# A change to a kernel

A Trainium2 kernel in Tile. Each change is traced through the code before it is run; then its result is given, and at the end why.

## The inputs

From the reference program:

~~~python
D_MODEL = 1024
BATCH = 1
SEQ = 256
DEPTH = 2
GRID_W = 64
CTX_LEN = 256
MLA_HEADS = 8
MLA_NOPE = 64
MLA_ROPE = 32
MLA_QK = MLA_NOPE + MLA_ROPE
MLA_V = 64
Q_LORA = 256
KV_LORA = 128
GQA_HEADS = 8
GQA_KV_HEADS = 2
GQA_GROUP = GQA_HEADS // GQA_KV_HEADS
GQA_HD = 64
N_EXPERTS = 16
N_GROUPS = 4
EXPERTS_PER_GROUP = N_EXPERTS // N_GROUPS
TOP_K = 2
FF_EXPERT = 512
FF_SHARED = 512
ROPE_THETA = 10000.0
EPS = 1e-6
Q_BLOCK = 128
IN_SIZES = (Q_LORA, KV_LORA, MLA_ROPE, GQA_HEADS * GQA_HD, GQA_KV_HEADS * GQA_HD, GQA_KV_HEADS * GQA_HD, 2 * D_MODEL)
IN_COLS = Q_LORA + KV_LORA + MLA_ROPE + GQA_HEADS * GQA_HD + 2 * GQA_KV_HEADS * GQA_HD + 2 * D_MODEL
kernel_name = 'hybrid_mla_gqa_grouped_moe_dit_block'
_drawn_inputs = setup_inputs
def setup_inputs(seed: int = 0) -> dict:
    key = jax.random.key(seed)
    ks = jax.random.split(key, 32)
    f32 = jnp.float32
    def nrm(k, shape, fan_in, mult=1.0):
        return jax.random.normal(k, shape, f32) * (mult * fan_in ** -0.5)
    def gain(k, shape):
        return 1.0 + 0.02 * jax.random.normal(k, shape, f32)
    L = DEPTH
    return {
        'x': jax.random.normal(ks[0], (BATCH, SEQ, D_MODEL), f32),
        'c': jax.random.normal(ks[1], (BATCH, D_MODEL), f32),
        'ctx': jax.random.normal(ks[2], (BATCH, CTX_LEN, D_MODEL), f32),
        'c_ctx': jax.random.normal(ks[3], (D_MODEL,), f32),
        'w_mod': nrm(ks[4], (L, D_MODEL, 6 * D_MODEL), D_MODEL, 0.5),
        'b_mod': 0.02 * jax.random.normal(ks[5], (L, 6 * D_MODEL), f32),
        'g_attn': gain(ks[6], (L, D_MODEL)),
        'g_ffn': gain(ks[7], (L, D_MODEL)),
        'w_in': nrm(ks[8], (L, D_MODEL, IN_COLS), D_MODEL),
        'g_cq': gain(ks[9], (L, Q_LORA)),
        'w_uq': nrm(ks[10], (L, Q_LORA, MLA_HEADS * MLA_QK), Q_LORA),
        'g_ckv': gain(ks[11], (L, KV_LORA)),
        'w_ukv': nrm(ks[12], (L, KV_LORA, MLA_HEADS * (MLA_NOPE + MLA_V)), KV_LORA),
        'g_qa': gain(ks[13], (L, MLA_QK)),
        'g_ka': gain(ks[14], (L, MLA_QK)),
        'g_qb': gain(ks[15], (L, GQA_HD)),
        'g_kb': gain(ks[16], (L, GQA_HD)),
        'w_oa': nrm(ks[17], (L, MLA_HEADS * MLA_V, D_MODEL), MLA_HEADS * MLA_V),
        'w_ob': nrm(ks[18], (L, GQA_HEADS * GQA_HD, D_MODEL), GQA_HEADS * GQA_HD),
        'w_out': nrm(ks[19], (L, D_MODEL, D_MODEL), D_MODEL),
        'w_router': nrm(ks[20], (D_MODEL, N_EXPERTS), D_MODEL),
        'b_router': 0.01 * jax.random.normal(ks[21], (N_EXPERTS,), f32),
        'w_e_gate': nrm(ks[22], (L, N_EXPERTS, D_MODEL, FF_EXPERT), D_MODEL),
        'w_e_up': nrm(ks[23], (L, N_EXPERTS, D_MODEL, FF_EXPERT), D_MODEL),
        'w_e_down': nrm(ks[24], (L, N_EXPERTS, FF_EXPERT, D_MODEL), FF_EXPERT),
        'w_s_gate': nrm(ks[25], (L, D_MODEL, FF_SHARED), D_MODEL),
        'w_s_up': nrm(ks[26], (L, D_MODEL, FF_SHARED), D_MODEL),
        'w_s_down': nrm(ks[27], (L, FF_SHARED, D_MODEL), FF_SHARED),
    }
def setup_inputs(seed=0):
    import zlib
    import numpy as np
    out = dict(_drawn_inputs(seed))
    spreads = {}
    factors = {'g_attn': 8.0,
     'g_cq': 8.0,
     'g_ckv': 8.0,
     'g_qa': 8.0,
     'g_ka': 8.0,
     'g_qb': 8.0,
     'g_kb': 8.0}
    for name, (base, spread) in spreads.items():
        noise = np.random.default_rng([zlib.crc32(name.encode()), seed]).standard_normal(out[name].shape)
        drawn = base * np.exp(spread * noise) if base else spread * noise
        out[name] = jnp.asarray(drawn.astype(out[name].dtype))
    for name, factor in factors.items():
        out[name] = (out[name] * factor).astype(out[name].dtype)
    return out
~~~

## The kernel

This version passes the check below. Parts that the changes do not touch are left out, as marked.

~~~python
import math
from collections import deque
from contextlib import ExitStack, contextmanager, nullcontext
from itertools import islice
import numpy as np
import concourse.bass as bass
import concourse.tile as tile
from concourse import mybir
from concourse.masks import make_identity
F32 = mybir.dt.float32
F32R = mybir.dt.float32r
I32 = mybir.dt.int32
# ... lines 13 to 16 left out
P = 128
D = 1024
KC = D // P
SEQ = 256
CTXN = 256
DEPTH = 2
GRID_W = 64
NH = 8
NOPE = 64
ROPE = 32
QK = NOPE + ROPE
HD = 64
KVL = 128
NE = 16
NG = 4
EPG = NE // NG
FF = 512
EPS = 1e-6
SCALE_A = QK ** -0.5
# ... lines 36 to 41 stand in the diff
E_AHEAD = 1
FILL_B = ([(0, 2), (0, 3), (0, 4), (0, 5)], [(1, 2), (1, 3), (1, 4), (1, 5)])
FILL_D = ([(1, 0), (1, 1)], [])
CONV = (-1, 0, 1, 2)
# ... lines 46 to 52 stand in the diff
SG = (4, 2)
HIA = (5, 5)
RAW2 = (3, 1)
EVERY = 5
GQ_AT = 10
STAT = 3
RAW3 = (4, 10, 0)
# ... lines 60 to 62 left out
CH = 2048
class Stream:
    def __init__(self, tc, raw, parts=(), size=CH, every=0):
        self.nc, self.size = tc.nc, size
        self.rp = deque(p for p, n in raw for _ in range(n))
        self.sp = [p for p, n in parts for _ in range(n)]
        self.ns = 0
        self.every = every
    def buf(self):
        self.rp.rotate(-1)
        p = self.rp[-1]
        return p if isinstance(p, bass.AP) else p.tile([P, CH], F32, tag="raw", name="raw")
    def further(self, *bufs):
        self.rp.extend(bufs)
    def raw(self, src, kc, n):
        v = self.buf()[:, :kc * n]
        self.nc.sync.dma_start(out=v, in_=src)
        return v.rearrange("p (k n) -> p k n", k=kc)
    def parts(self, n):
        hp, lp = self.sp[self.ns % len(self.sp)]
        self.ns += 1
        return (hp.tile([P, self.size], F32R, tag="hi", name="hi")[:, :n],
                lp.tile([P, self.size], F32R, tag="lo", name="lo")[:, :n])
    def load(self, src, kc, n):
        return self.convert(self.raw(src, kc, n), kc, n)
    def pieces(self, v, kc, n, order=lambda i: nullcontext()):
        nc = self.nc
        st = min(kc, self.size // n)
        for k0 in range(0, kc, st):
            h, lo = (a.rearrange("p (k n) -> p k n", k=st) for a in self.parts(st * n))
            with order(k0 // st):
                nc.scalar.copy(out=h, in_=v[:, k0:k0 + st])
                eng = nc.gpsimd if self.every and self.ns % self.every == 0 else nc.vector
                eng.tensor_tensor(out=lo, in0=v[:, k0:k0 + st], in1=h.bitcast(F32), op=ALU.subtract)
            yield [(h[:, k], lo[:, k]) for k in range(st)]
    def convert(self, *a):
        return [w for ws in self.pieces(*a) for w in ws]
    def feed(self, srcs, ahead=0):
        def made():
            for src in srcs:
                yield from self.pieces(self.raw(src, 4, 512), 4, 512)
        gen, row = made(), deque()
        while True:
            row.extend(islice(gen, 1 + ahead - len(row)))
            if not row:
                return
            yield row.popleft()
def build(tc, I, out, dbg=None):
    nc = tc.nc
    es = ExitStack()
    def pool(st, name, bufs=1, **kw):
        if kw.get("space") is None:
            kw["reuse_waits"] = "tile"
        return st.enter_context(tc.tile_pool(name=name, bufs=bufs, **kw))
    cp = pool(es, "consts")
    dp = pool(es, "dram", space=bass.MemoryType.DRAM)
    ps = pool(es, "ps", 2, space=PSUM)
    pq = pool(es, "pq", 3, space=PSUM)
    pt = pool(es, "pt", 2, space=PSUM)
    pm = pool(es, "pm", 1, space=PSUM)
# ... lines 123 to 134 left out
    def tr_bank(name="tr"):
        return pt.tile([P, 512], F32, tag="tr", name=name)
    def f(ap):
        return ap.bitcast(F32)
    def ct(shape, name, dt=F32):
        return cp.tile([P] + list(shape), dt, name=name)
    ident = ct([P], "ident")
    make_identity(nc, ident)
    neghalf = ct([32], "neghalf")
    nc.vector.memset(neghalf, -0.5)
    rope = ct([2, 192], "rope")
    nc.gpsimd.dma_start(out=rope, in_=I["rope_tab"].rearrange("(t p) c -> p t c", p=P))
    tri = ct([P], "tri")
# ... lines 148 to 150 left out
    ones = ct([P], "ones")
    nc.vector.memset(ones, 1.0)
    iota_e = ct([NE], "iota_e")
    nc.gpsimd.iota(iota_e, pattern=[[1, NE]], base=0, channel_multiplier=0, allow_small_or_imprecise_dtypes=True)
    iota_p = ct([1], "iota_p")
    nc.gpsimd.iota(iota_p, pattern=[[0, 1]], base=0, channel_multiplier=1, allow_small_or_imprecise_dtypes=True)
    iota_r = ct([P], "iota_r")
    nc.gpsimd.iota(iota_r, pattern=[[1, P]], base=0, channel_multiplier=0, allow_small_or_imprecise_dtypes=True)
    half = ct([NE], "half")
    nc.gpsimd.iota(half, pattern=[[0, NE // 2], [64, 2]], base=0, channel_multiplier=0,
                   allow_small_or_imprecise_dtypes=True)
    starts = ct([NB + 1], "starts")
# ... lines 163 to 201 stand in the diff
    frows = dp.tile([TL[0], D], F32, name="frows")
    yrows = dp.tile([2 * TL[0], D], F32, name="yrows")
    NBLK = [1 + -(-(TL[l] - SLOTS[l]) // FURTHER[l]) for l in range(DEPTH)]
    tabd = [dp.tile([NBLK[0] - 1, NE, P, 3], I32, name="tabd0"),
# ... lines 206 to 212 stand in the diff
    def mm3(o, ah, al, bh, bl, start, stop):
        nc.tensor.matmul(o, ah, bh, start=start, stop=False)
        nc.tensor.matmul(o, ah, bl, start=False, stop=False)
        nc.tensor.matmul(o, al, bh, start=False, stop=stop)
    def split(h, lo, src):
        return (nc.scalar.copy(out=h, in_=src),
                TT(out=lo, in0=src, in1=f(h), op=ALU.subtract))
    @contextmanager
    def queued(*ins):
        with ExitStack() as st:
            for i in ins:
                st.enter_context(tc.issue_after(i.ins))
            yield
# ... lines 226 to 235 stand in the diff
            for c, x in ((0, t * P - NOROW), (2, t * P + r_ * TL[0] - NOROW)):
                nc.gpsimd.tensor_scalar(out=pay[:, r_, t, c:c + 1], in0=iota_p, scalar1=float(x), scalar2=None,
                                        op0=ALU.add)
    modA, modB = {}, {}
    mrow = [dp.tile([4, 2, D], F32, name=f"mrow{l}") for l in range(DEPTH)]
    def put_row(l, v, src, ss):
# ... lines 242 to 244 left out
    def get_row(dst, l, v, s, eng=nc.sync):
        eng.dma_start(out=dst, in_=mrow[l][v, s:s + 1].to_broadcast([P, D]))
    ffnA, ffnB = ct([KC], "ffnA"), ct([KC], "ffnB")
    def put_cols(dst, src, q):
        tb = tr_bank()
        for c in range(2):
            nc.tensor.transpose(tb[:, c * P:(c + 1) * P], src[:, c * P:(c + 1) * P], ident)
# ... lines 252 to 257 left out
            TS(out=o, in0=src, scalar1=A_, scalar2=B_, op0=ALU.mult, op1=ALU.add)
    def mod_piece(stm, l, i):
        box = []
        def step(k2):
            if k2 == 0:
                box.append(pm.tile([P, 256], F32, tag="md", name="md"))
# ... lines 264 to 273 stand in the diff
                for j in range(4):
                    nc.tensor.matmul(box[0][32 * j:32 * j + 32, :], cs32[:, l, k, :], w[:, kk, 256 * j:256 * j + 256],
                                     start=k == 0, stop=k == KC - 1, tile_position=(0, 32 * j))
            if k2 == KC // 2 - 1:
                dst = modsb[:, i] if i < 2 else box[1]
                TT(out=dst, in0=box[0], in1=dst, op=ALU.add)
                if i == 4:
                    a2 = sp.tile([P, 256], F32, tag="a2", name="a2", bufs=1)
                    nc.vector.scalar_tensor_tensor(out=a2, in0=dst, scalar=1.0, in1=gfr,
                                                   op0=ALU.add, op1=ALU.mult)
                if l == DEPTH - 1 and i in (3, 4):
                    put_cols(ffnA if i == 4 else ffnB, a2 if i == 4 else dst, 2 * l)
                elif i >= 2:
                    put_row(l, {2: 0, 4: 1, 3: 2, 5: 3}[i], a2 if i == 4 else dst, (0,) if l == DEPTH - 1 else (0, 1))
        return [lambda k2=k2: step(k2) for k2 in range(KC // 2)]
    def mod_half(stm, hf):
        md = pm.tile([P, 2, 256], F32, tag="md", name="md")
        for i in range(2):
            for k0 in (0, 4):
                w = stm.raw(I["w_mod"][0, i, 2 * hf + k0 // 4], 4, 512)
                for kk in range(4):
                    k = k0 + kk
                    for j in range(2):
                        o = 64 * hf + 32 * j
                        last_ = nc.tensor.matmul(md[o:o + 32, i], cs32[:, 0, k, :], w[:, kk, 256 * j:256 * j + 256],
                                                 start=k == 0, stop=k == KC - 1, tile_position=(0, o))
        r = slice(64 * hf, 64 * hf + 64)
        TT(out=modsb[r], in0=md[r], in1=modsb[r], op=ALU.add)
        return last_
    def mod_cols(l, hfs=(0, 1)):
        if l not in modA:
            modA[l], modB[l] = ct([2, KC], f"modA{l}"), ct([2, KC], f"modB{l}")
        js = slice(2 * hfs[0], 2 * hfs[-1] + 2)
        tb = tr_bank()
        for i in range(2):
            for c in range(2):
                o = (2 * i + c) * P
                nc.tensor.transpose(tb[:, o:o + P], modsb[:, i, P * c:P * c + P], ident)
        v = tb.rearrange("p (i c j q) -> p i j c q", i=2, c=2, j=4)
        g, A, B = (a.rearrange("p s (j c) -> p s j c", j=4)[:, :, js]
                   for a in (gcol(l, 16, 8).unsqueeze(1), modA[l], modB[l]))
        for s in range(2):
            nc.vector.tensor_copy(B[:, s], v[:, 0, js, :, 2 * l + s])
            nc.vector.scalar_tensor_tensor(out=A[:, s], in0=v[:, 1, js, :, 2 * l + s], scalar=1.0, in1=g[:, 0],
# ... lines 318 to 320 left out
    def clear_rows(p_):
        z = p_.tile([P, 256], F32, tag="zero", name="zero", bufs=1)
        nc.gpsimd.memset(z, 0.0)
        v = yrows.rearrange("(n p) d -> p n d", p=P)
        for c in range(4):
            nc.sync.dma_start(out=v[:, :, 256 * c:256 * c + 256], in_=z.unsqueeze(1).to_broadcast([P, 2 * TL[0] // P, 256]))
    rst = ct([4, 2], "rst")
    def row_stat(t, jk):
        for c in range(2):
            ACT(jk, xs[:, t, 512 * c:512 * c + 512], AF.Square, accum_out=rst[:, t, c:c + 1])
        TT(out=rst[:, t, 0:1], in0=rst[:, t, 0:1], in1=rst[:, t, 1:2], op=ALU.add)
        return rstd_of(rst[:, t, 0:1], rst[:, t, 0:1], D)
# ... lines 333 to 340 stand in the diff
        Q0 = 4 - NTQ
        T = NTQ * P
        qc = Q0 * P
        strs = (0,) if last else (0, 1)
        les = ExitStack()
        if l == 0:
            load_gq(0)
        gqa, gka = gq[:, 0:QK], gq[:, QK:2 * QK]
        gqb, gkb = gq[:, 2 * QK:2 * QK + HD], gq[:, 2 * QK + HD:]
        hc_es = ExitStack()
        hc = pool(hc_es, f"hc{l}")
        def h_tile(name, shape=(512,), dt=F32):
            n = int(np.prod(shape))
            t = hc.tile([P, 512], dt, tag="H", name=name, bufs=HB[l])[:, :n]
# ... lines 355 to 358 left out
        def c_tile(name, dt=F32):
            return hc.tile([P, 512], dt, tag="C", name=name, bufs=6)
        def hs(shape, name):
            return hc.tile([P] + list(shape), F32, name=f"{name}{l}")
        sg_es = ExitStack()
        if last:
# ... lines 365 to 375 stand in the diff
        def norm(t):
            xn = []
            for c in range(2):
                xn.append(h_tile(f"xn{t}{c}"))
                TS(out=xn[c], in0=xs[:, t, 512 * c:512 * c + 512], scalar1=rst[:, t, 0:1], scalar2=None,
                   op0=ALU.mult)
            return xn
        def turned_rows(t, xn, c):
            s_ = stream_of(t)
            tb = tr_bank()
            for k in range(4):
                nc.tensor.transpose(tb[:, k * P:(k + 1) * P], xn[c][:, k * P:(k + 1) * P], ident)
            hr = c_tile("hr")
# ... lines 389 to 392 left out
            return split(hh[:, 4 * c:4 * c + 4, t * P:(t + 1) * P], hl[:, 4 * c:4 * c + 4, t * P:(t + 1) * P],
                         hr.rearrange("p (k q) -> p k q", k=4))
        if l:
            for t in range(4):
                if t not in stat:
                    stat[t] = row_stat(t, c_tile("jk"))
                with queued(*tail[t - 1][1:]) if t else nullcontext():
# ... lines 400 to 403 left out
        def in_part(k0, c0, n):
            o = D * c0 + k0 * P * n
            return I["w_in"][l, o:o + 4 * P * n].rearrange("(p f) -> p f", p=P)
        def w_half(k0, c0, n, order=lambda i: nullcontext()):
            return stA.convert(stA.raw(in_part(k0, c0, n), 4, n), 4, n, order)
        def proj(c0, n, tiles, evac, order=lambda i: nullcontext()):
            ws = [w for k0 in (0, 4) for w in w_half(k0, c0, n, lambda i: order(k0 // 2 + i))]
            for t in tiles:
                pb = mm_bank()
                for k in range(KC):
                    mm3(pb[:, :n], hh[:, k, t * P:(t + 1) * P], hl[:, k, t * P:(t + 1) * P],
                        *ws[k], k == 0, k == KC - 1)
# ... lines 416 to 422 left out
        def headnorm(src, dst):
            a, d = src.shape[1:]
            sq = hc.tile([P, 512], F32, tag="sq", name="sq", bufs=1)[:, :a * d].rearrange("p (a d) -> p a d", a=a)
            GT(out=sq, in0=src, in1=src, op=ALU.mult)
            nc.vector.tensor_reduce(out=dst, in_=sq, axis=AX.X, op=ALU.add)
        def rope_apply(x, tabc, tabs):
            nh, w = x.shape[1:]
            hw = w // 4
            m = hc.tile([P, 512], F32, tag="rp", name="rp", bufs=1)[:, :nh * w].rearrange("p (h w) -> p h w", h=nh)
            m2 = hc.tile([P, 512], F32, tag="rp2", name="rp2", bufs=1)[:, :nh * w].rearrange("p (h w) -> p h w", h=nh)
            GT(out=m, in0=x, in1=tabc.unsqueeze(1).to_broadcast([P, nh, w]), op=ALU.mult)
            for a in range(2):
                for b in range(2):
                    d0 = a * 2 * hw + b * hw
                    s0 = a * 2 * hw + (1 - b) * hw
                    TT(out=m2[:, :, d0:d0 + hw], in0=x[:, :, s0:s0 + hw],
                       in1=tabs[:, d0:d0 + hw].unsqueeze(1).to_broadcast([P, nh, hw]), op=ALU.mult)
            TT(out=x, in0=m, in1=m2, op=ALU.add)
        def fold(g, off, w, name):
# ... lines 442 to 444 left out
            GT(out=c, in0=rope[:, :, off:off + w], in1=g.unsqueeze(1).to_broadcast([P, 2, w]), op=ALU.mult)
            for a in range(2):
                for b in range(2):
                    d0 = a * 2 * hw + b * hw
                    s0 = a * 2 * hw + (1 - b) * hw
                    GT(out=s[:, :, d0:d0 + hw], in0=rope[:, :, off + w + d0:off + w + d0 + hw],
                       in1=g[:, s0:s0 + hw].unsqueeze(1).to_broadcast([P, 2, hw]), op=ALU.mult)
            return c, s
        with queued(*stat.values()):
            tqa = fold(gqa[:, NOPE:], 0, ROPE, "tqa")
            tka = fold(gka[:, NOPE:], 0, ROPE, "tka")
            tqb = fold(gqb, 64, HD, "tqb")
            tkb = fold(gkb, 64, HD, "tkb")
        gkk = hs([QK], "gkk")
# ... lines 459 to 462 left out
        def ev1(t, pb):
            nc.scalar.copy(out=tok1[t][:, 0:384], in_=pb[:, 0:384])
            nc.vector.tensor_copy(kr[:, t], pb[:, 384:416])
            jk = c_tile("jk")
            ACT(jk[:, :256], pb[:, 0:256], AF.Square, accum_out=ss1[:, t:t + 1])
            ACT(jk[:, 256:384], pb[:, 256:384], AF.Square, accum_out=ss1[:, 4 + t:5 + t])
# ... lines 469 to 474 left out
        def k_prep():
            rstd_of(flat(grk), flat(gssk), HD)
            for t in range(4):
                k3 = kvb[t // 2][:, t % 2, 0:128].rearrange("p (h d) -> p h d", h=2)
                TT(out=k3, in0=k3, in1=grk[:, t].unsqueeze(2).to_broadcast([P, 2, HD]), op=ALU.mult)
                if t < 2:
                    GT(out=k3, in0=k3, in1=gkb.unsqueeze(1).to_broadcast([P, 2, HD]), op=ALU.mult)
# ... lines 482 to 484 left out
            for g in range(2):
                tb = tr_bank()
                for t in range(4):
                    kd = hc.tile([P, 2, HD], F32, tag="kd", name="kd", bufs=2)
                    nc.gpsimd.tensor_copy(kd, kvb[t // 2][:, t % 2, g * HD:(g + 1) * HD].unsqueeze(1)
                                          .to_broadcast([P, 2, HD]))
                    nc.tensor.transpose(tb[:, t * P:(t + 1) * P], flat(kd), ident)
                kh = h_tile(f"gkh{g}", dt=F32R)
                kl = h_tile(f"gkl{g}", dt=F32R)
                split(kh, kl, tb)
                kts.append((kh, kl))
            return kts
        def ev2(t, pb):
            qb[t] = h_tile(f"qb{t}", (8, HD))
            nc.scalar.copy(out=qb[t], in_=pb.rearrange("p (h d) -> p h d", h=8))
            headnorm(qb[t], gssq[:, t])
            rstd_of(grq[:, t], gssq[:, t], HD)
            TS(out=gnq[:, t], in0=grq[:, t], scalar1=-SCALE_B, scalar2=None, op0=ALU.mult)
            TS(out=grq[:, t], in0=grq[:, t], scalar1=SCALE_B, scalar2=None, op0=ALU.mult)
            if t < 2:
                GT(out=qb[t], in0=qb[t], in1=gqb.unsqueeze(1).to_broadcast([P, 8, HD]), op=ALU.mult)
            else:
                rope_apply(qb[t], tqb[0][:, t - 2], tqb[1][:, t - 2])
        if l:
            proj(0, 416, range(4), ev1, lambda i: queued(*tail[CONV[i]]) if CONV[i] >= 0 else nullcontext())
        else:
            xns = [norm(t) for t in range(4)]
            pbs = [mm_bank()[:, :416] for _ in range(4)]
            def first_rows(ts, c, ws):
                for t in ts:
                    for k in range(4):
                        kk = 4 * c + k
                        mm3(pbs[t], hh[:, kk, t * P:(t + 1) * P], hl[:, kk, t * P:(t + 1) * P], *ws[k], kk == 0, kk == KC - 1)
            mod_half(stA, 0)
# ... lines 519 to 521 left out
            ws = w_half(0, 0, 416)
            first_rows(range(MID), 0, ws)
            with queued(mod_half(stA, 1)):
                first_rows(range(MID, 4), 0, ws)
            mod_cols(0, (1,))
            for t in range(4):
                tail.append(turned_rows(t, xns[t], 1))
# ... lines 529 to 537 stand in the diff
        for j in range(3):
            tb = tr_bank()
            for t in range(4):
                nc.tensor.transpose(tb[:, t * P:(t + 1) * P], tok1[t][:, j * P:(j + 1) * P], ident)
            cT.append(c_tile(f"cT{j}", F32R))
            cTl.append(c_tile(f"cTl{j}", F32R))
            split(cT[j], cTl[j], tb)
        proj(928, 256, range(4), ev3, (lambda i: nullcontext()) if l else (lambda i: queued(*tail[CONV0[i]])))
        kts = k_prep()
        proj(416, 512, range(Q0, 4), ev2)
        def wgain(src, kc, n, g, name):
            v = stA.raw(src, kc, n)
# ... lines 550 to 555 left out
        def mla_prep(q):
            ka = [h_tile(f"ka{i}", (2, 2, QK)) for i in range(2)]
            vv = h_tile("vv", (4, 2, 64))
            qa = {i: h_tile(f"qa{i}", (2, 2, QK)) for i in range(Q0 // 2, 2)}
# ... lines 560 to 564 left out
            wkh, wkl = wgain(I["w_ukv"][l, q], 1, 256, gcol(l, 36, 1), "wk")
            wqh, wql = wgain(I["w_uq"][l, q], 2, 192, gcol(l, 32, 2), "wq")
            for i in range(2):
                pb = m2_bank()
                for u in range(2):
# ... lines 570 to 577 left out
                    nc.gpsimd.tensor_copy(ka[i][:, u, :, NOPE:], kr[:, t].unsqueeze(1).to_broadcast([P, 2, ROPE]))
                headnorm(ka[i].rearrange("p a b d -> p (a b) d"), ssk[:, i])
            rstd_of(flat(rk), flat(ssk), QK)
            for i in range(2):
                kf = ka[i].rearrange("p a b d -> p (a b) d")
                TT(out=kf, in0=kf, in1=rk[:, i].unsqueeze(2).to_broadcast([P, 4, QK]), op=ALU.mult)
                w = QK if i == 0 else NOPE
                GT(out=kf[:, :, 0:w], in0=kf[:, :, 0:w], in1=gkk[:, 0:w].unsqueeze(1).to_broadcast([P, 4, w]),
# ... lines 586 to 588 left out
            for i in range(Q0 // 2, 2):
# ... lines 590 to 598 left out
                rstd_of(rq[:, i], ssq[:, i], QK)
                TS(out=nq[:, i], in0=rq[:, i], scalar1=-SCALE_A, scalar2=None, op0=ALU.mult)
                TS(out=rq[:, i], in0=rq[:, i], scalar1=SCALE_A, scalar2=None, op0=ALU.mult)
            if not last:
                qf = qa[0].rearrange("p a b d -> p (a b) d")[:, :, NOPE:]
                GT(out=qf, in0=qf, in1=gqa[:, NOPE:].unsqueeze(1).to_broadcast([P, 4, ROPE]), op=ALU.mult)
# ... lines 605 to 607 left out
        def wtiles(name, n):
            return stA.parts(n)
        quarter = {q: mla_prep(q) for q in range(2)}
        for i4 in range(4):
            c0 = 1184 + i4 * 512
            ws = [w for k0 in (0, 4) for w in stA.load(in_part(k0, c0, 512), 4, 512)]
            for j in range(4):
                pb = mm_bank()
                for k in range(KC):
                    wh, wl = ws[k]
                    mm3(pb[:, :T], wh[:, j * P:(j + 1) * P], wl[:, j * P:(j + 1) * P],
                        hh[:, k, qc:qc + T], hl[:, k, qc:qc + T], k == 0, k == KC - 1)
                g = gates[:, i4 * 4 + j] if last else sA.tile([P, T], F32, tag="gst", name="gst", bufs=2)
                ACT(g, pb[:, :T], AF.Sigmoid)
                if not last:
                    nc.sync.dma_start(out=sgd[i4 * 4 + j], in_=g)
        a_es.close()
        o_es = ExitStack()
        op = pool(o_es, f"o{l}", side="right")
        oh = [op.tile([P, T], F32R, name=f"oh{i}") for i in range(8)]
        ol = [op.tile([P, T], F32R, name=f"ol{i}") for i in range(8)]
# ... lines 629 to 634 stand in the diff
            return sp.tile([P, n], F32, tag=name, name=name, bufs=4)
        def evac(i, o, src):
            (nc.scalar.copy if i % 2 == 0 else nc.vector.tensor_copy)(out=o, in_=src)
        def mla_pair(qa, ka, vv, rq, nq):
            kt, qt = [], []
            for h in range(2):
                for dst, src, t0, tag in ((kt, ka, 0, "kt"), (qt, qa, Q0, "qt")):
                    tb = tr_bank()
                    n = (4 - t0) * P
                    for t in range(t0, 4):
                        nc.tensor.transpose(tb[:QK, (t - t0) * P:(t - t0 + 1) * P], src[t // 2][:, t % 2, h], ident)
                    dst.append(bp.tile([P, 512], F32, tag=tag, name=tag, bufs=4))
                    evac(h + len(qt), dst[h][:QK, :n], tb[:QK, :n])
            def qmm(j, pb, t, nkeys):
                c = (t - Q0) * P
                nc.tensor.matmul(pb, qt[j][:QK, c:c + P], kt[j][:QK, :nkeys], start=True, stop=True)
# ... lines 651 to 654 left out
        def gqa_pair(p_):
            g = p_ // 2
            tb = tr_bank()
            for t in range(Q0, 4):
                nc.tensor.transpose(tb[:, (t - Q0) * P:(t - Q0 + 1) * P], flat(qb[t][:, 2 * p_:2 * p_ + 2]), ident)
            qs = []
            for j, (a, b) in enumerate(((0, 64), (64, 0))):
                q = bp.tile([P, 512], F32R, tag="qt", name="qs", bufs=4)
                nc.scalar.copy(out=q[a:a + 64, :T], in_=tb[a:a + 64, :T])
                TT(out=q[b:b + 64, :T], in0=tb[a:a + 64, :T], in1=f(q[a:a + 64, :T]), op=ALU.subtract)
# ... lines 665 to 674 left out
        def probs(pair, t, n, nkeys):
            qmm, sc, nsc, vst = pair
            out_ = []
            for j in range(2):
# ... lines 679 to 682 left out
                mx, bi, sm, rs = (tiny(nm, 2)[:, :n] for nm in ("mx", "bi", "sm", "rs"))
                nc.vector.tensor_reduce(out=mx, in_=v, axis=AX.X, op=ALU.max)
                TT(out=bi, in0=mx, in1=nsc(j, t, n), op=ALU.mult)
                pr = bp.tile([P, n, nkeys], F32, tag="pr", name="pr", bufs=8)
# ... lines 687 to 689 left out
                GT(out=pr, in0=pr, in1=rs.unsqueeze(2).to_broadcast([P, n, nkeys]), op=ALU.mult)
                out_.append(pr)
            return out_
        def values(pair, t, n, nkeys, prs, d):
# ... lines 694 to 696 left out
            for j in range(2):
                tb = tr_bank("ptr")
                for c in range(kc):
                    for i in range(n):
                        x = (c * n + i) * P
                        nc.tensor.transpose(tb[:, x:x + P], prs[j][:, i, c * P:(c + 1) * P], ident)
                pts.append(bp.tile([P, 512], F32, tag="pt", name="pt", bufs=4))
# ... lines 704 to 710 left out
            split(oh[d][:, c0:c0 + n * P], ol[d][:, c0:c0 + n * P], po)
# ... lines 712 to 715 left out
        for pl, i in FILL_B[l]:
            fill += mod_piece(stB, pl, i)
        steps = [(i, *w) for i in order for w in [(2, 1, 512), (3, 1, 512)] + ([] if last else [(0, 2, 256)])]
        pairs, prq = {}, []
        nf = np_ = 0
        for n, (i, *w) in enumerate(steps):
            if i in prep_at and steps[n - 1][0] != i:
                quarter[prep_at[i]] = mla_prep(prep_at[i])
            while np_ < min(len(steps), n + AHEAD + 1):
                ip = steps[np_][0]
                if ip not in pairs:
                    pairs[ip] = gqa_pair(ip) if ip < 4 else mla_pair(*quarter[ip - 4])
                prq.append(probs(pairs[ip], *steps[np_][1:]))
                np_ += 1
            done = values(pairs[i], *w, prq.pop(0), (4 + i) % 8)
            nn = FILL_BY[l](n + 1, len(steps)) * len(fill) // len(steps)
            if not last and n == len(steps) - CLR:
                clear_rows(bp)
            for g in fill[nf:nn]:
                with queued(done) if n >= FILL_HOLD[l] else nullcontext():
                    g()
            nf = nn
        b_es.close()
        hc_es.close()
        les.close()
        if dbg is not None and dbg[0] == f"oT{l}":
            for i in range(8):
                nc.sync.dma_start(out=dbg[1][i * P:(i + 1) * P, :T], in_=f(oh[i]))
        r_es = ExitStack()
        raw2 = [(pool(r_es, f"raw2{l}", RAW3[0]), RAW3[0])] if last else []
        w_es = ExitStack()
        wpool = part_pools(w_es, f"W{l}", PARTS[l][0])
        c_es = ExitStack()
        stC = Stream(tc, [rawp] + raw2, [wpool] + ([part_pools(c_es, f"C{l}", PARTS[l][1])] if last and PARTS[l][1] else []), CH // 2)
        yp = pool(c_es, f"y{l}")
        yhl = [[yp.tile([P, T], F32R, name=f"y{p_}{i}") for i in range(8)] for p_ in "hl"]
# ... lines 752 to 754 left out
        m_es = ExitStack()
        mp = pool(m_es, f"mrg{l}")
        yh, yl = yhl
        for cg in range(2):
            wo = [stC.load(I[nm][l, cg], 4, 512) for nm in ("w_oa", "w_ob")]
            for j in range(4):
                i = cg * 4 + j
                n, b = SG
                if not last and j % n == 0:
                    sgt = [mp.tile([P, n, T], F32, tag="sg", name="sg", bufs=b) for br in range(2)]
# ... lines 765 to 767 left out
                for br in range(2):
                    s = gates[:, 8 * br + i] if last else sgt[br][:, j % n]
                    pb = mm_bank()
                    for k in range(4):
                        wh, wl = wo[br][k]
                        mm3(pb[:, :T], wh[:, j * P:(j + 1) * P], wl[:, j * P:(j + 1) * P],
                            oh[br * 4 + k], ol[br * 4 + k], k == 0, k == 3)
                    TT(out=s, in0=s, in1=pb[:, :T], op=ALU.mult)
                    sg.append(s)
                GT(out=sg[0], in0=sg[0], in1=sg[1], op=ALU.add)
                split(yh[i], yl[i], sg[0])
        m_es.close()
        o_es.close()
        sg_es.close()
        if not last:
            stC = Stream(tc, [rawp], [part_pools(c_es, f"C{l}", PARTS[l][1]), wpool], CH // 2)
        x_es = ExitStack()
        if last:
            xp = pool(x_es, f"fx{l}", side="right")
        ab_es = ExitStack()
        ab = pool(ab_es, f"ab{l}", side="right")
# ... lines 789 to 792 left out
        if not last:
            A2 = {s: bcast("A2", 1, s, ab) for s in strs}
            B2 = {s: bcast("B2", 2, s, ab) for s in strs}
        wout = [[w for k0 in (0, 4) for w in stC.load(I["w_out"][l, blk, k0 // 4], 4, 512)]
                for blk in range(2)]
        for t in range(Q0, 4):
            for blk in range(2):
                pb = mm_bank()
                c = (t - Q0) * P
                for k in range(KC):
                    mm3(pb, yh[k][:, c:c + P], yl[k][:, c:c + P], *wout[blk][k], k == 0, k == KC - 1)
                tmp = yp.tile([P, 512], F32, tag="rtmp", name="rtmp", bufs=2)
# ... lines 805 to 807 left out
        def shared_raw(st, nm):
            return [st.raw(I[nm][l, c], 4, 512) for c in range(2)]
# ... lines 810 to 813 left out
        c_es.close()
# ... lines 815 to 818 left out
        mes = ExitStack()
        f_es = ExitStack()
        if last:
            w_es.close()
            raw2.append((pool(r_es, f"raw3{l}", RAW3[1]), RAW3[1]))
            stD = Stream(tc, [rawp] + raw2)
        else:
            raw2 = [(pool(w_es, f"raw2{l}", RAW2[0]), RAW2[0])]
            stD = Stream(tc, [rawp] + raw2, [wpool], CH // 2)
        rt = pool(f_es, f"rt{l}")
        if last:
            fx = xp.tile([P, KC, T], F32, name="fx")
# ... lines 831 to 836 stand in the diff
        def small(shape, name, dt=F32):
            return rt.tile([P] + list(shape), dt, name=name)
        if not last:
            xp = pool(x_es, f"fx{l}", side="right")
        ss = xp.tile([P, 4], F32, name="ss")
        r = xp.tile([P, 4], F32, name="r")
        frs = []
        for t in range(NT):
# ... lines 845 to 849 left out
            if last:
# ... lines 851 to 859 left out
            for c in range(2):
                tb = tr_bank()
                for k in range(4):
                    kk = 4 * c + k
                    nc.tensor.transpose(tb[:, k * P:(k + 1) * P], fr[:, kk * P:(kk + 1) * P], ident)
                if last:
# ... lines 866 to 868 left out
                else:
                    o = (slice(None), slice(4 * c, 4 * c + 4), slice(t * P, (t + 1) * P))
                    split(fh[o], fl[o], tb.rearrange("p (k q) -> p k q", k=4))
        if not last:
            x_es.close()
        ab_es.close()
        if not last:
            raw2.append((pool(mes, f"raw3{l}", RAW2[1], side="right"), RAW2[1]))
            stD.further(*[raw2[1][0]] * RAW2[1])
        fp_ = pool(mes, f"ffn{l}", side="right")
        sh = fp_.tile([P, 4, T], F32, name="sh")
        lg = mm_bank("router")
        if last:
            for t in range(NT):
                for k in range(KC):
                    routed = nc.tensor.matmul(lg[:, NE * t:NE * (t + 1)], fx[:, k, t * P:(t + 1) * P], wr_raw[:, k],
                                              start=k == 0, stop=k == KC - 1)
        else:
            for k in range(KC):
                nc.tensor.matmul(lg[:2 * NE, :T], wr[:, k], fh[:, k], start=k == 0, stop=False)
                nc.tensor.matmul(lg[:2 * NE, :T], wr[:, k], fl[:, k], start=False, stop=k == KC - 1)
            lt = small([T], "lt")
            nc.vector.tensor_copy(lt[:2 * NE], lg[:2 * NE, :T])
            lg = tr_bank()
            for t in range(NT):
                nc.tensor.transpose(lg[:, 2 * NE * t:2 * NE * (t + 1)], lt[:2 * NE, t * P:(t + 1) * P],
                                    ident[:2 * NE, :2 * NE])
        js = [slice(j * P, (j + 1) * P) for j in range(4)]
        def shared_half(nm, raw):
            ws = [w for v in raw for w in stD.convert(v, 4, 512)]
            for j in range(4):
                pb = mm_bank()[:, :T]
                for k in range(KC):
                    mm3(pb, ws[k][0][:, js[j]], ws[k][1][:, js[j]], fh[:, k], fl[:, k], k == 0, k == KC - 1)
                if nm == "w_s_gate":
                    ACT(sh[:, j], pb, AF.Silu)
                else:
                    TT(out=sh[:, j], in0=sh[:, j], in1=pb, op=ALU.mult)
        def shared_steps(raw):
            pbs = [mm_bank()[:, :T] for _ in range(4)]
            for n, v in enumerate(raw):
                with queued((yield pbs)):
                    for kk in range(4):
                        for j in range(4):
                            k = 4 * n + kk
                            nc.tensor.matmul(pbs[j], v[:, kk, js[j]], fx[:, k], start=k == 0, stop=k == KC - 1)
            yield pbs
        sc = small([NT, NE], "scr")
        if last:
# ... lines 918 to 922 left out
        if last:
# ... lines 924 to 929 left out
        TT(out=sel, in0=sc, in1=brt.unsqueeze(1).to_broadcast([P, NT, NE]), op=ALU.add)
# ... lines 931 to 943 left out
        def first_max(src, n, name):
# ... lines 945 to 948 left out
            TT(out=oh_, in0=src, in1=mx.unsqueeze(2).to_broadcast([P, NT, n]), op=ALU.is_equal)
            TS(out=oh_, in0=oh_, scalar1=-100.0, scalar2=100.0, op0=ALU.mult, op1=ALU.add)
            TT(out=oh_, in0=oh_, in1=iota_e[:, :n].unsqueeze(1).to_broadcast([P, NT, n]), op=ALU.add)
            nc.vector.tensor_reduce(out=ix, in_=oh_, axis=AX.X, op=ALU.min)
            TT(out=oh_, in0=oh_, in1=ix.unsqueeze(2).to_broadcast([P, NT, n]), op=ALU.is_equal)
# ... lines 954 to 957 left out
        TT(out=msk.rearrange("p t (g e) -> p (t g) e", g=NG), in0=g4,
           in1=gm.rearrange("p t g -> p (t g)").unsqueeze(2).to_broadcast([P, NT * NG, EPG]), op=ALU.add)
        A = [first_max(msk, NE, "f1")]
        m2 = small([NT, NE], "m2")
        TS(out=m2, in0=A[0], scalar1=-2e30, scalar2=None, op0=ALU.mult)
        TT(out=m2, in0=m2, in1=msk, op=ALU.add)
        A.append(first_max(m2, NE, "f2"))
        M = small([NT + 1, NE], "M")
        TT(out=M[:, :NT], in0=A[0], in1=A[1], op=ALU.add)
# ... lines 967 to 993 left out
        slot = fp_.tile([P, 2, NT], F32, name="slot")
# ... lines 995 to 1005 left out
        if last:
# ... lines 1007 to 1066 left out
            B = bring(cm0[:, 0])
# ... lines 1068 to 1075 left out
            gt2 = pool(mes, f"gt2{l}", side="right").tile([P, len(strs), D], F32, name="gt2")
# ... lines 1077 to 1123 left out
            for r_ in range(NR):
# ... lines 1125 to 1137 left out
                B = nxt
# ... lines 1139 to 1159 left out
        else:
# ... lines 1161 to 1193 left out
                    rows_ = tabp.tile([P, NE], F32, tag="rows", name="rows")
# ... lines 1195 to 1204 left out
            gt2 = pool(mes, f"gt2{l}", side="right").tile([P, len(strs), D], F32, name="gt2")
# ... lines 1206 to 1279 left out
            def quarters(st, srcs, q):
                es_ = [(P * q + 32 * j) // C for j in range(4)]
                for e in es_:
                    if callable(srcs[e]):
                        srcs[e] = [st.raw(s_, 4, 512) for s_ in srcs[e]()]
# ... lines 1285 to 1287 left out
            for g_ in range(NE // 4):
                def by_expert(of, nm):
                    return [lambda e=4 * g_ + i: of(nm, lambda w: w[l, e]) for i in range(4)]
# ... lines 1291 to 1311 left out
            x_pool.close()
# ... lines 1313 to 1318 left out
            def row_back(t, y0, y1):
                nc.sync.dma_start(out=y0, in_=yrows[t * P:(t + 1) * P])
                nc.sync.dma_start(out=y1, in_=yrows[T + t * P:T + (t + 1) * P])
                return y0, y1
            fe_es = ExitStack()
            ep_, ep = ep, pool(fe_es, f"fex{l}", 2)
            stE = Stream(tc, [(pool(fe_es, f"fraw{l}", 2), 2)])
            cv = nc.values_load(cnti[0:1, 0:1], min_val=0, max_val=T)
            with tc.If(cv > C):
# ... lines 1328 to 1332 left out
                for r_ in range(2):
                    hot = ep.tile([P, NT, NE], F32, tag="hot", name="hot")
                    TT(out=hot, in0=ex[:, r_].unsqueeze(2).to_broadcast([P, NT, NE]),
                       in1=iota_e.unsqueeze(1).to_broadcast([P, NT, NE]), op=ALU.is_equal)
# ... lines 1337 to 1341 left out
                with tc.For_i(0, NE, 1) as e:
                    tb2 = ep.tile([P, nb, 3], I32, tag="tb2", name="tb2", bufs=1)
# ... lines 1344 to 1348 left out
                    def whole(of, nm):
                        return [[stE.raw(s_, 4, 512) for s_ in of(nm, dyn)]] * 4
# ... lines 1351 to 1358 left out
            fe_es.close()
            ep = ep_
            ys = []
            for t in range(NT):
                if t == 2:
                    y = [tabp.tile([P, D], F32, tag="xg", name="y", bufs=3) for _ in range(2)]
                elif t < 2:
                    y = [ep.tile([P, D], F32, tag="xt", name="y") for _ in range(2)]
                else:
                    y = rawp[0].tile([P, CH], F32, tag="raw", name="raw").rearrange("p (i d) -> p i d", i=2)
# ... lines 1369 to 1374 left out
            rowf = ep.tile([P, NT], F32, tag="rowf", name="rowf", bufs=1)
            for t in range(NT):
                TS(out=rowf[:, t:t + 1], in0=tab[:, NB - 1, 0:1], scalar1=float(-t * P), scalar2=None, op0=ALU.add)
            for t in range(NT):
                o1 = tabp.tile([P, P], F32R, tag="oh", name="oh", bufs=4)
                TS(out=o1, in0=iota_r, scalar1=rowf[:, t:t + 1], scalar2=None, op0=ALU.is_equal)
                for c in range(2):
                    pb = mm_bank("yl")
                    x = slice(512 * c, 512 * c + 512)
                    nc.tensor.matmul(pb, ident, ys[t][0][:, x], start=True, stop=False)
# ... lines 1385 to 1388 left out
                if t < STAT:
                    stat[t] = row_stat(t, tm)
            e_es.close()
            mes.close()
            r_es.close()
# ... lines 1394 to 1396 left out
    for l in range(DEPTH):
# ... lines 1398 to 1400 left out
    es.close()
def rope_table():
    def ang(pos, half):
        inv = np.float32(10000.0) ** (-np.arange(0, half, 2, dtype=np.float32) / np.float32(half))
        return pos.astype(np.float32)[:, None] * inv[None, :].astype(np.float32)
    tok = np.arange(SEQ)
    row, col = tok // GRID_W, tok % GRID_W
    parts = []
    for w in (ROPE, HD):
        ar, ac = ang(row, w // 2), ang(col, w // 2)
        c = np.concatenate([np.cos(ar), np.cos(ar), np.cos(ac), np.cos(ac)], 1)
# ... lines 1412 to 1419 stand in the diff
    kc = min(4, k // P)
    w = w.reshape(*a, k // (kc * P), kc, P, m // n, n)
    i = len(a)
    w = w.transpose(*range(i), i + 3, i, i + 2, i + 1, i + 4)
    return w.reshape(*a, m // n, k // (kc * P), P, kc * n)
def laid_out(a):
    a = {k: np.asarray(v) for k, v in a.items()}
    for nm in ("w_e_gate", "w_e_up", "w_s_gate", "w_s_up"):
        a[nm] = by_rows(a[nm])[..., 0, :, :, :]
    for nm in ("w_e_down", "w_s_down", "w_oa", "w_ob"):
        a[nm] = by_rows(a[nm])[..., 0, :, :]
    a["w_out"] = by_rows(a["w_out"])
    a["w_ukv"] = by_rows(a["w_ukv"], 256)[..., 0, :, :]
    a["w_uq"] = by_rows(a["w_uq"], 192)[..., 0, :, :]
    a["w_router"] = by_rows(a["w_router"], NE).reshape(2, P, 4 * NE).transpose(1, 0, 2).reshape(P, KC * NE)
# ... lines 1435 to 1440 stand in the diff
    w[0, :2] = first
    a["w_mod"] = w
    return a
def kernel(**inputs):
    import concourse.bacc as _bacc
    from concourse.bass_utils import run_bass_kernel_spmd as _run
    nc = _bacc.Bacc("TRN2", target_bir_lowering=False, num_devices=1)
    arrays, I = {}, {}
    inputs = laid_out(inputs)
    for name in _INS + ["rope_tab"]:
        a = rope_table() if name == "rope_tab" else np.ascontiguousarray(inputs[name])
        arrays[f"in_{name}_dram"] = a
        I[name] = nc.dram_tensor(f"in_{name}_dram", a.shape, mybir.dt.from_np(a.dtype), kind="ExternalInput").ap()
    out = nc.dram_tensor("out_0_dram", (1, SEQ, D), F32, kind="ExternalOutput").ap()
    with tile.TileContext(nc, schedule_with_timeline_sim=True) as tc:
        build(tc, I, out)
    r = _run(nc, [arrays], core_ids=[0])
    return r.results[0]["out_0_dram"]
~~~

## The check

Each version is built for the chip and then run in the instruction-level simulator with its race detector on. The run must end, and the outputs must be finite and agree with the reference within bounds. A version can fail by a data race, a semaphore race, a deadlock, NaN or inf, wrong values, a read of memory that it has not written, or a refusal by the build. The simulator fills memory that was never written with NaN and refuses most reads of bytes that still belong to an earlier tile. Tile gives a tile its slot at its first write; tiles of one tag take their slots in the order in which the code first writes them, while other ready work may be reordered; a deadlock over slots is found when the kernel is built. The race detector takes semaphore waits and drains, with what follows from them, as order. Queue order serves between TensorE's matmuls and transposes, except in the row-tile case below; on another engine it does not order a compute instruction's write after an earlier compute instruction's read, whatever the distance. It also counts as data races, when nothing orders them, two engines on one PSUM bank and 32-partition quadrant, reads included; two matmuls from different row tiles of one tiling mode into one bank and quadrant; and two Pool instructions in which different Q7 cores both read or both write the same 16 partitions, the cores being counted from each operand's start partition. A wait on an engine's compute instruction covers its earlier compute instructions. Most reads of SBUF or PSUM bytes last written under another tensor's name are refused, padding included.

## Change 1, to the kernel above

~~~diff
--- before.py
+++ after.py
@@ -36,6 +36,7 @@
 SCALE_B = HD ** -0.5
 SLOTS = (96, 64)
 FURTHER = (128, 64)
+NRAW = 4
 RAW4 = 7
 AHEAD = 3
 DOWN_AT = 6
@@ -46,7 +47,7 @@
 FILL_BY = (lambda n, m: n, lambda n, m: n)
 FILL_HOLD = (16, 6)
 CLR = 3
-HB = (20, 16)
+HB = (19, 16)
 MID = 2
 CONV0 = (1, 3, 3, 3)
 UP_AT = 1
@@ -163,39 +164,19 @@
     nc.gpsimd.iota(starts, pattern=[[P, NB + 1]], base=0, channel_multiplier=0, allow_small_or_imprecise_dtypes=True)
     brt = ct([NE], "brt")
     nc.gpsimd.dma_start(out=brt, in_=I["b_router"].rearrange("(o e) -> o e", o=1).to_broadcast([P, NE]))
+    cols = ct([38], "cols")
+    nc.scalar.dma_start(out=cols, in_=I["cols"])
     xs = pool(es, "xs", side="right").tile([P, 4, D], F32, name="xs")
     for t in range(4):
         src = I["ctx"][0] if t < 2 else I["x"][0]
         nc.scalar.dma_start(out=xs[:, t], in_=src[(t % 2) * P:(t % 2) * P + P])
     modsb = ct([2, 256], "modsb")
-    nc.vector.memset(modsb, 0.0)
+    nc.gpsimd.dma_start(out=modsb, in_=I["b_mod"][:, 0:2])
     gfr = ct([256], "gfr")
-    nc.vector.memset(gfr, 0.0)
-    def bias_rows(l):
-        for s in range(2):
-            nc.sync.dma_start(out=modsb.rearrange("(j r) i f -> j r i f", j=4)[:, 2 * l + s],
-                              in_=I["b_mod"][l].rearrange("(i j f) -> j i f", i=6, j=4)[:, 0:2])
-    def gain_rows(l):
-        for s in range(2):
-            nc.sync.dma_start(out=gfr.rearrange("(j r) f -> j r f", j=4)[:, 2 * l + s],
-                              in_=I["g_ffn"][l].rearrange("(j f) -> j f", j=4))
-    i_es = ExitStack()
-    ip = pool(i_es, "init", side="right")
-    rows = ip.tile([38, P], F32, name="rows")
-    nc.sync.dma_start(out=rows[0:8], in_=I["c"].rearrange("o (k p) -> (o k) p", p=P))
-    nc.sync.dma_start(out=rows[8:16], in_=I["c_ctx"].rearrange("(k p) -> k p", p=P))
-    nc.sync.dma_start(out=rows[16:32], in_=I["g_attn"].rearrange("l (k p) -> (l k) p", p=P))
-    nc.sync.dma_start(out=rows[32:36], in_=I["g_cq"].rearrange("l (k p) -> (l k) p", p=P))
-    nc.sync.dma_start(out=rows[36:38], in_=I["g_ckv"].rearrange("l (k p) -> (l k) p", p=P))
-    bias_rows(0)
-    cols = ct([38], "cols")
-    tb = tr_bank()
-    nc.tensor.transpose(tb[:, :38], rows, ident[:38, :38])
-    nc.vector.tensor_copy(cols, tb[:, :38])
     cs32 = ct([DEPTH, KC, 32], "cs32")
     nc.vector.memset(cs32, 0.0)
-    for l in range(DEPTH):
-        ACT(cs32[:, l, :, 2 * l:2 * l + 2], cols[:, 0:16].rearrange("p (s k) -> p k s", s=2), AF.Silu)
+    silus = [ACT(cs32[:, l, :, 2 * l:2 * l + 2], cols[:, 0:16].rearrange("p (s k) -> p k s", s=2), AF.Silu)
+             for l in range(DEPTH)]
     def gcol(l, k0, n):
         return cols[:, k0 + l * n:k0 + (l + 1) * n]
     TL = (512, 256)
@@ -206,7 +187,7 @@
             dp.tile([NBLK[1] - 1, NE // 2, P, 2 * TL[1] // P], F32, name="tabd1")]
     sgd = dp.tile([16, P, TL[0]], F32, name="sgd")
     sp = pool(es, "small", 2)
-    rawp = (pool(es, "raw", 4), 4)
+    rawp = (pool(es, "raw", NRAW), NRAW)
     def part_pools(st, name, n):
         return ((pool(st, "hi" + name, n), pool(st, "lo" + name, n)), n)
     xst = {}
@@ -226,10 +207,6 @@
     def rstd_of(dst, ss, n):
         TS(out=dst, in0=ss, scalar1=1.0 / n, scalar2=EPS, op0=ALU.mult, op1=ALU.add)
         return GT(out=dst, in0=dst, in1=neghalf[:, :ss.shape[-1]], op=ALU.pow)
-    wr_raw = ip.tile([P, KC, NE], F32, name="wr_raw")
-    nc.gpsimd.dma_start(out=wr_raw, in_=I["w_router"].rearrange("p (k e) -> p k e", k=KC))
-    wr = ct([KC, 2 * NE], "wr", F32R)
-    split(wr[:, :, 0:NE], wr[:, :, NE:], wr_raw)
     pay = ct([2, TL[0] // P, 3], "pay")
     for r_ in range(2):
         for t in range(TL[0] // P):
@@ -264,10 +241,7 @@
                 if i >= 2:
                     b = sp.tile([P, 256], F32, tag="mb", name="mb", bufs=1)
                     box.append(b)
-                    nc.gpsimd.memset(b, 0.0)
-                    for s in range(2):
-                        nc.sync.dma_start(out=b.rearrange("(j r) f -> j r f", j=4)[:, 2 * l + s],
-                                          in_=I["b_mod"][l].rearrange("(i j f) -> i j f", i=6, j=4)[i])
+                    nc.sync.dma_start(out=b, in_=I["b_mod"][:, i])
             w = stm.raw(I["w_mod"][l, i, k2], 2, D)
             for kk in range(2):
                 k = 2 * k2 + kk
@@ -333,8 +307,7 @@
     stat = {}
     gq = ct([2 * QK + 2 * HD], "gq")
     def load_gq(l):
-        for nm, o, n in (("g_qa", 0, QK), ("g_ka", QK, QK), ("g_qb", 2 * QK, HD), ("g_kb", 2 * QK + HD, HD)):
-            nc.gpsimd.dma_start(out=gq[:, o:o + n], in_=I[nm][l:l + 1].to_broadcast([P, n]))
+        nc.gpsimd.dma_start(out=gq, in_=I["gq"][l:l + 1].to_broadcast([P, 2 * QK + 2 * HD]))
     def layer(l):
         last = l == DEPTH - 1
         NTQ = 2 if last else 4
@@ -365,11 +338,11 @@
             gates = pool(sg_es, "gates", side="right").tile([P, 16, T], F32, name="gates")
         a_es = ExitStack()
         sA = pool(a_es, f"S{l}")
-        stA = Stream(tc, [rawp], [part_pools(a_es, f"A{l}", HIA[l])], CH // 2)
+        stA = Stream(tc, [rawp] + ([] if l else [(pool(a_es, "raw1"), 1)]), [part_pools(a_es, f"A{l}", HIA[l])], CH // 2)
         if l == 0:
-            i_es.close()
-            for t in range(4):
-                row_stat(t, c_tile("jk"))
+            with queued(*silus):
+                for t in range(4):
+                    row_stat(t, c_tile("jk"))
         hh = sA.tile([P, KC, 512], F32R, name="hh")
         hl = sA.tile([P, KC, 512], F32R, name="hl")
         tail = []
@@ -529,9 +502,7 @@
             first_rows(range(4), 1, w_half(4, 0, 416))
             for t in range(4):
                 ev1(t, pbs[t])
-            bias_rows(1)
-            for i in range(DEPTH):
-                gain_rows(i)
+            nc.sync.dma_start(out=gfr, in_=I["g_ffn"])
         TS(out=ss1[:, 0:4], in0=ss1[:, 0:4], scalar1=0.5, scalar2=None, op0=ALU.mult)
         rstd_of(r1, ss1, KVL)
         cT, cTl = [], []
@@ -629,6 +600,7 @@
         b_es = ExitStack()
         bp = pool(b_es, f"att{l}")
         stB = Stream(tc, [rawp])
+        stA.rp = stB.rp
         def wtiles(name, n):
             return [bp.tile([P, n], F32R, tag=name + c, name=name + c, bufs=1) for c in "hl"]
         def tiny(name, n=1):
@@ -831,6 +803,10 @@
             wr_raw = gfr[:, 0:KC * NE].rearrange("p (k e) -> p k e", k=KC)
             nc.sync.dma_start(out=wr_raw, in_=I["w_router"].rearrange("p (k e) -> p k e", k=KC))
         else:
+            wr = rt.tile([P, KC, 2 * NE], F32R, name="wr")
+            wr_raw = rt.tile([P, KC, NE], F32, name="wr_raw")
+            nc.sync.dma_start(out=wr_raw, in_=I["w_router"].rearrange("p (k e) -> p k e", k=KC))
+            split(wr[:, :, 0:NE], wr[:, :, NE:], wr_raw)
             fT = pool(f_es, f"fT{l}")
             fl = fT.tile([P, KC, T], F32R, name="fl")
             fh = fT.tile([P, KC, T], F32R, name="fh")
@@ -1412,8 +1388,7 @@
         s = np.concatenate([-np.sin(ar), np.sin(ar), -np.sin(ac), np.sin(ac)], 1)
         parts += [c, s]
     return np.concatenate(parts, 1).astype(np.float32)
-_INS = ['x', 'c', 'ctx', 'c_ctx', 'w_mod', 'b_mod', 'g_attn', 'g_ffn', 'w_in', 'g_cq', 'w_uq', 'g_ckv', 'w_ukv',
-        'g_qa', 'g_ka', 'g_qb', 'g_kb', 'w_oa', 'w_ob', 'w_out', 'w_router', 'b_router',
+_INS = ['x', 'ctx', 'cols', 'w_mod', 'b_mod', 'g_ffn', 'w_in', 'w_uq', 'w_ukv', 'gq', 'w_oa', 'w_ob', 'w_out', 'w_router', 'b_router',
         'w_e_gate', 'w_e_up', 'w_e_down', 'w_s_gate', 'w_s_up', 'w_s_down']
 def by_rows(w, n=512):
     *a, k, m = w.shape
@@ -1435,6 +1410,13 @@
     w = a["w_in"]
     groups = [(0, 416), (416, 512), (928, 256)] + [(1184 + 512 * i, 512) for i in range(4)]
     a["w_in"] = np.concatenate([by_rows(w[:, :, c:c + n], n).reshape(DEPTH, -1) for c, n in groups], 1)
+    a["cols"] = np.concatenate([a[nm].reshape(-1, P) for nm in ("c", "c_ctx", "g_attn", "g_cq", "g_ckv")]).T
+    b, g = np.zeros((4, 32, 6, 256), np.float32), np.zeros((4, 32, 256), np.float32)
+    for l in range(DEPTH):
+        b[:, 2 * l:2 * l + 2] = a["b_mod"][l].reshape(6, 4, 256).transpose(1, 0, 2)[:, None]
+        g[:, 2 * l:2 * l + 2] = a["g_ffn"][l].reshape(4, 1, 256)
+    a["b_mod"], a["g_ffn"] = b.reshape(P, 6, 256), g.reshape(P, 256)
+    a["gq"] = np.concatenate([a.pop(nm) for nm in ("g_qa", "g_ka", "g_qb", "g_kb")], 1)
     w = a["w_mod"].reshape(DEPTH, 4, 2, P, 6, D).transpose(0, 4, 1, 3, 2, 5).reshape(DEPTH, 6, 4, P, CH)
     first = by_rows(a["w_mod"][0, :, :2 * D]).reshape(2, 4, P, CH)
     w = w.copy()
~~~

### Trace

1. Hunks in order.
- `NRAW = 4`: names the constant of pool "raw"; same value.
- `HB = (19, 16)`: tag "H" in layer 0 drops from 20 to 19 slots of 2048 bytes.
- `cols` [128, 38] is loaded by a ScalarE-queue DMA from the new host array; the `rows` loads, the transpose and pool "init" go. `modsb` [128, 2, 256] comes from one GpSimd DMA; the memsets of `modsb` and `gfr` go, with `bias_rows` and `gain_rows`. The Silu instructions are kept in `silus`.
- `rawp` uses `NRAW`.
- The early `wr_raw` and `wr` are removed.
- `mod_piece`: `b` (tag "mb") is filled by one DMA of `I["b_mod"][:, i]`.
- `load_gq`: one broadcast DMA of 320 columns.
- `stA` gains pool "raw1" (one slot, 8192 bytes) in layer 0; the first `row_stat` calls queue behind `silus`.
- `gfr` is filled by one DMA.
- `stA.rp = stB.rp` after `a_es.close()`.
- Layer 0 makes `wr` (1024 bytes) and `wr_raw` (512 bytes) in pool `rt`.
- `_INS` and `laid_out` build `cols`, `b_mod`, `g_ffn`, `gq` on the host.

2. Does `cols` hold the same values? Row counts of `reshape(-1, P)`: `c` 8, `c_ctx` 8, `g_attn` 2×1024/128 = 16, `g_cq` 2×256/128 = 4, `g_ckv` 2. The sum is 38, at offsets 0, 8, 16, 32, 36, the offsets of the old `rows` and of `gcol(l, 16, 8)`, `gcol(l, 32, 2)`, `gcol(l, 36, 1)`. `.T` gives [128, 38], and `np.ascontiguousarray(inputs[name])` makes it dense. All 152 bytes per partition are written under the name `cols` before the Silu reads them.

3. Does the host `b_mod` match the old scatter? The old code put `b_mod[l]` as (i, j, f) into partition 32j + 2l + s. The host writes `b[:, 2 * l:2 * l + 2]` from `reshape(6, 4, 256).transpose(1, 0, 2)[:, None]`, shape [4, 1, 6, 256], broadcast over s. For j = 0, l = 0 this is partitions 0 and 1; for j = 3, l = 1 partitions 98 and 99. Other rows are zero, as the memset left them. `g` follows the same map with `reshape(4, 1, 256)`. The layouts agree.

4. Is the layer 1 bias in `modsb` intact, now that it is loaded at the start and not after `ev1`? `mod_half` runs `TT(out=modsb[r], in0=md[r], in1=modsb[r], op=ALU.add)`. The stationary operand `cs32[:, 0, k, :]` is zero outside columns 0 and 1, so `md` rows 2 and 3 of each quadrant are zero and the bias passes unchanged. Later `mod_piece(…, 1, 0)` and `(1, 1)` use `cs32[:, 1]`, nonzero in columns 2 and 3 only, and add onto that bias once. `mod_cols` picks column `2 * l + s` of the transposed block, so the other layer's finite values stay in other columns. The sums equal the old ones.

5. Does the fuller `b` disturb pieces with i ≥ 2? `b` now carries both layers' bias rows, where it had zeros for the other layer. `TT(out=dst, in0=box[0], in1=dst)` and the `a2` product work per partition. `put_cols` receives `2 * l` as its selector and `put_row` receives `l`; their bodies are partly left out. Before the change the other layer's rows of `a2` already held (0 + 1) × `gfr`, nonzero, so for i = 4 the selection by row was needed already. The DMA writes all 128 partitions, which replaces the memset as first write of the single "mb" slot.

6. `gfr` lost its memset. Its first write is now `nc.sync.dma_start(out=gfr, in_=I["g_ffn"])`, [128, 256] to [128, 256], in stage A of layer 0. The printed reader is `in1=gfr` at i == 4, traced in `FILL_B[0]` and `FILL_B[1]`, both later. The reuse `wr_raw = gfr[:, 0:KC * NE]` in the last layer comes after piece (1, 4). No read precedes the write.

7. `gq`: the concatenation has 96 + 96 + 64 + 64 = 320 columns in the order of the slices `gqa, gka, gqb, gkb`. The popped names are gone from `_INS`, and no printed line still reads `I["g_qa"]`, `I["c"]` or `I["g_cq"]`. The source is a partition broadcast, the same form as `brt`, into an F32 destination with no cast.

8. Can `stA` touch "raw1" after `a_es.close()`? In layer 0 `rp` is [raw, raw, raw, raw, raw1]; `buf()` rotates, so calls 1 to 4 take "raw", call 5 takes "raw1", call 10 again. `mla_prep` runs later through `quarter[prep_at[i]] = mla_prep(prep_at[i])`, and `wgain` calls `stA.raw`. The line `stA.rp = stB.rp` stands after the close and before that loop, and `stB.rp` holds only `rawp`. `wgain` takes its parts through `wtiles`, which is rebound to `bp`. In layer 1 both deques held four references to one pool, so sharing alters nothing. The closed pool is not reached.

9. Can five raw slots deadlock? Each raw tile is read by a conversion or by `mod_half` matmuls traced directly after it. `mod_half` takes four tiles in sequence, each released by its eight matmuls. Among the raw tiles an extra slot only removes waits. The new edges from `queued(*silus)` put Square activations behind the two Silu instructions on ScalarE; those depend only on the `cols` DMA and the `cs32` memset, neither of which needs `row_stat`. No cycle forms.

10. Do 19 "H" slots cover the peak in layer 0? Printed users: `xn` 8 tiles, released after the turns. Then `tok1` (up to 4) and `kvb` (2), whose allocations are left out, `kts` 4, `qb` 4, and per quarter `ka` 2, `vv` 1, `qa` 2, so 5. `tok1` ends at the `cT` transposes, before `k_prep`. With two quarters prepared: 2 + 4 + 4 + 10 = 20 if both `kvb` tiles stay in "H" to that point. That count exceeds 19, so it needs resolving. The twentieth tile is `qa1` of quarter 1, first written before the gate projection in trace order. Its slot could come from quarter 0, whose `ka` and `qa` are freed by the transposes in `mla_pair`; those need only `tr_bank`, "kt" and "qt". That wait would hold `stA` consumers only if traced work blocks behind it, and Tile may reorder other ready work. Whether `kvb` uses `h_tile`, and how long it lives, is in left-out lines, as are `order` and `prep_at`. As a cross-check, layer 1 counts 2 + 4 + 2 + 2×4 = 16, equal to `HB[1]`, which suggests 20 was the exact simultaneous count in layer 0. With 19, one tile must wait for a release in the attention stage.

11. Does that wait close a cycle? The readers of quarter 0 write into `bp`, opened after `a_es.close()`, so `bp` likely takes bytes of `sA` and the "A0" part pools. Quarter 1's `qa1` is produced from `wqh, wql`, which the first `wtiles` takes from `stA.parts`, a pool of `a_es`; `cT` lives in `hc`. A "kt" tile lying on that part slot would wait for the `qa1` matmul's reads. The `u` = 0 matmuls write PSUM (`m2_bank`) and do not need the "H" slot, which leaves one bank held until the copy. The gates use `mm_bank` and the pair uses `tr_bank`. Score matmuls may want that pool, but it has at least two banks. No certain cycle follows from the printed lines.

12. Space: stage A gains 8192 and loses 2048 ("H"), 1024 (`wr`) and the "init" pool; `rt` gains 1536. The totals cannot be formed from the printed lines.

13. The router `wr` in `rt`: `split` writes both halves, columns 0:16 and 16:32, from `wr_raw` before `wr[:, k]` is read in a later `else` branch. Layer 1 reads only its own `wr_raw`. ScalarE and VectorE read SBUF here, and Tile orders them behind the DMA.

14. No wrong value, unwritten read or race was found. Two risks stay possible and neither is certain: a slot deadlock from `HB = (19, 16)`, and a refusal for space. The riskiest new access is `stA.raw` from the late `mla_prep`, closed by `stA.rp = stB.rp`. The forecast is a pass, with the deadlock as the first alternative.

Verdict before the run: it passes the check (chance of passing: 70 in 100).

### Result

The version deadlocked.

~~~text
DeadlockException: Deadlock detected!
Tile qa1_1126 (needed by I-1229, InstActivation from kernel.py::568) is waiting for a slot of tag 'H' of pool 'hc0' (bufs=19); all of that tag's slots are held by gkh0_788, gkh1_805, gkl0_789, gkl1_806, ka0_1122, ka0_983, ka1_1123, ka1_984, kvb0_198, kvb1_199, qa0_1125, qa0_986, qa1_987, qb0_854, qb1_889, qb2_924, qb3_966, vv_1124, vv_985.
Tile tr_1829 (needed by I-1830, InstMatmult from kernel.py::617) is waiting for a slot of tag 'tr' (without tag= or offset=, a tile's tag is its name) of pool 'pt' (bufs=2); all of that tag's slots are held by tr_1815, tr_1822.
Tile raw_3078 (needed by I-3079, InstDMACopy from kernel.py::80) is waiting for a slot of tag 'raw' (without tag= or offset=, a tile's tag is its name) of pool 'raw' (bufs=4); all of that tag's slots are held by raw_2118, raw_2124, raw_2833, raw_2839.
Tile mb_3478 (needed by I-3479, InstDMACopy from kernel.py::244) is waiting for a slot of tag 'mb' (without tag= or offset=, a tile's tag is its name) of pool 'small' (bufs=1); all of that tag's slots are held by mb_3076.
If the tiles on a line above must be live at the same time, raise bufs= for their tag or give some of them another tag.
  line 1437, in kernel: with tile.TileContext(nc, schedule_with_timeline_sim=True) as tc:
~~~

## Trying a fix

Step 10 found it: `HB = (19, 16)` leaves qa1_1126 without a slot, with kvb 2, gkh/gkl 4, qb 4, ka 4, vv 2 and qa 3 holding all 19. The repair needs the twentieth slot and 2048 bytes from stage A, since "raw1" likely used up that room.

~~~diff
--- before.py
+++ after.py
@@ -48,5 +48,5 @@
 FILL_HOLD = (16, 6)
 CLR = 3
-HB = (19, 16)
+HB = (20, 16)
 MID = 2
 CONV0 = (1, 3, 3, 3)
@@ -589,5 +589,5 @@
                     mm3(pb[:, :T], wh[:, j * P:(j + 1) * P], wl[:, j * P:(j + 1) * P],
                         hh[:, k, qc:qc + T], hl[:, k, qc:qc + T], k == 0, k == KC - 1)
-                g = gates[:, i4 * 4 + j] if last else sA.tile([P, T], F32, tag="gst", name="gst", bufs=2)
+                g = gates[:, i4 * 4 + j] if last else sA.tile([P, T], F32, tag="gst", name="gst", bufs=1)
                 ACT(g, pb[:, :T], AF.Sigmoid)
                 if not last:
~~~

Twenty "H" slots carried the same tiles before the change. One "gst" slot returns 2048 bytes, so stage A keeps the failing version's total. Each gate tile only waits for the previous tile's store, which closes no cycle. The attention stage holds 1024 bytes less than the original, because `wr` left the constants. Stage A, or the 1536 bytes added to `rt`, may still be refused for space; a pass is more likely. Chance of passing: 84 in 100.

The patched version passed the check.

The pass confirms that the two lines together cure the slot deadlock for the check; the patched version was not run on a chip. "raw1" and the host-built arrays stay. Given up are the 19-slot saving in layer 0 and the second "gst" slot, so each gate activation waits for the previous tile's store. That stage A needed those 2048 bytes is a guess at left-out lines: no run tested `HB = (20, 16)` alone.

## Why change 1 failed

The rule is in the message: tiles of one tag that must be live together need that many `bufs`, or some of them another tag. `HB = (20, 16)` protected the original kernel. The printed last readers of the `ka`, `qa` and `qb` tiles are transposes in the attention stage, evacuated into `bp`, which opens after `a_es.close()`. The second line of the message shows that stage stuck too: `kernel.py::617` is the transpose in `mla_pair`, and its `tr_1829` waits for a slot while `tr_1815` and `tr_1822` hold both. The message does not print why those two are not released; likely `bp`'s first writes wait for stage-A tiles whose readers sit behind the blocked tile.

On a chip. The build stops while the instructions are being ordered, so no program exists and nothing reaches a chip.

The trace in hindsight. Step 10 counted correctly, "2 + 4 + 4 + 10 = 20", matched layer 1 to `HB[1]`, and concluded that one tile must wait for a release in the attention stage. Its false step was to say that the transposes of `mla_pair` "need only `tr_bank`, "kt" and "qt"": "kt" and "qt" are tiles of `bp`, so the release likely also depends on bytes that stage A still holds.

Step 11 went wrong in the weight it gave to "No certain cycle follows from the printed lines". It tested one edge through `bp`, the part slot read by the `qa1` matmul, and otherwise weighed only PSUM banks. It did not check that `mla_pair` could run to its end while stage A still had a blocked tile.

The printed code pointed the other way. `mla_pair` needs four `tr_bank()` tiles from a pool of 2, and each is freed by `evac` into `bp`. `gqa_pair` depends on `bp` too. A count of 20 against 19 slots, with the printed last readers of `ka`, `qa` and `qb` behind that boundary, should have ranked the deadlock first.

Step 14 forecast a pass and put the deadlock only as the first alternative. The runs report no refusal for space. The patched version keeps "raw1" but gives up one "gst" slot, so it does not show that there was space to spare. The counts in steps 2, 3, 7 and 13 hold.

To carry over. When a change lowers `bufs` for a tag below the counted number of simultaneous tiles, follow each holder's releasing reader through everything it needs, including PSUM slots and pools opened after the waiting tile's stage closes. If every release needs bytes or slots that stay held until the waiting tile is written, expect a slot deadlock at build.
